# Transformer layer with adaptive modulation, differential and top-k attention, gated feed-forward

A Trainium2 kernel in Tile, and a series of changes to it. Each change is traced through the code, then its result is given.

The kernel normalises and transposes `x` into `xT`, modulates it, and projects it in five groups of contraction tiles (`GROUPS`) that add up in `PR`. Attention jobs, the `w_o` product, the residual and a gated feed-forward of three chunks follow. `wload` brings each weight block into a `raw` slot and splits it into `hi` and `lo` halves, and `mm3` forms three products per tile in PSUM. The modulation vectors are computed in `units` of load and use, run between weight blocks by `ada_step`; a block sums either in the `ad` bank or in `aacc` tiles, and its `finish` is run by a later call. Semaphores are generated from the tile accesses, so reads, writes and the slots of each tag decide the order.

## The kernel

This version passes the check below.

~~~python
import math
from contextlib import ExitStack
import numpy as np
import concourse.bacc as _bacc
import concourse.bass as bass
import concourse.tile as tile
from concourse import mybir
from concourse.bass_utils import run_bass_kernel_spmd as _run
from concourse.masks import make_identity
from concourse._compat import with_exitstack
F32 = mybir.dt.float32
F32R = mybir.dt.float32r
I32 = mybir.dt.int32
BF16 = mybir.dt.bfloat16
AF = mybir.ActivationFunctionType
ALU = mybir.AluOpType
AX = mybir.AxisListType
PSUM = bass.MemoryType.PSUM
P = 128
S = 256
T = 2
D = 2048
KT = D // P
NPROJ = 5456
DFF = 5632
EPS = 1e-6
NEG = -(2.0 ** 100)
TOPK = min(256, S // 4)
C_DQ, C_DK, C_DV, C_SQ, C_SK, C_SV, C_IQ, C_IK, C_IW = (
    0, 1024, 2048, 3072, 4096, 4224, 4352, 5376, 5440)
LAM_INIT = 0.8 - 0.6 * math.exp(-0.3 * 0)
IDX_SCALE = (16 ** -0.5) * (64 ** -0.5)
INV_FREQ = [float(np.float32(500000.0 ** (-(2 * i) / 32.0))) for i in range(16)]
TWO_PI = 2.0 * math.pi
GROUPS = (1, 1, 2, 4, 8)
GA_DVE = (2, 3)
GA_POOL = (2, 3)
F_DVE = (2,)
A_DVE = ()
X_AT = (512, 1024, 2048)
PIN = True
RATE = (1, 1, 1, 2)
ATT = 1
FRATE = 2
RAW = 6
WB = 3
AHEAD = 3
GF_EVERY = 2
NSPLIT = 2
NCOLS = 113
CW1 = 6.28125
CW2 = 0.0019350051879882812
CW3 = TWO_PI - CW1 - CW2
class Packed:
    def __init__(self, flat):
        self.flat, self.at, self.loads = flat, 0, []
    def take(self, k0, nk, c0, n):
        a, self.at = self.at, self.at + P * nk * n
        self.loads.append((a, k0, nk, c0, n))
        return self.flat[a:self.at].rearrange("(p k n) -> p k n", k=nk, n=n)
    def lay_out(self, w):
        o = np.empty(w.size, w.dtype)
        assert self.at == w.size
        for a, k0, nk, c0, n in self.loads:
            v = w[k0 * P:(k0 + nk) * P, c0:c0 + n].reshape(nk, P, n)
            o[a:a + P * nk * n] = v.transpose(1, 0, 2).reshape(-1)
        return o
@with_exitstack
def layer(ctx, tc, x, vecs, positions, w_ada, b_ada, g_attn_post, g_ffn_post, w_in, lambda_q1,
          lambda_k1, lambda_q2, lambda_k2, w_o, w_gate, w_up, w_down, out):
    nc = tc.nc
    PE, DVE, ACT, POOL, SP = nc.tensor, nc.vector, nc.scalar, nc.gpsimd, nc.sync
    uid = [0]
    def nm(s):
        uid[0] += 1
        return f"{s}{uid[0]}"
    const = ctx.enter_context(tc.tile_pool(name="const", bufs=1))
    wp = ctx.enter_context(tc.tile_pool(name="wp", bufs=1))
    big = ctx.enter_context(tc.tile_pool(name="big", bufs=1))
    mmp = ctx.enter_context(tc.tile_pool(name="mmp", bufs=4, space=PSUM))
    trp = ctx.enter_context(tc.tile_pool(name="trp", bufs=3, space=PSUM))
    adp = ctx.enter_context(tc.tile_pool(name="adp", bufs=1, space=PSUM))
    def mm_bank():
        return mmp.tile([P, 512], F32, tag="mm", name=nm("mm"))
    def tr_bank():
        return trp.tile([P, 512], F32, tag="tr", name=nm("tr"))
    def ct(shape, name, dt=F32):
        return const.tile(shape, dt, tag=name, name=name)
    ident = ct([P, P], "ident")
    make_identity(nc, ident)
    ones = ct([P, P], "ones")
    POOL.memset(ones, 1.0)
    nhalf = ct([P, 8], "nhalf")
    POOL.memset(nhalf, -0.5)
    M = ct([P, 384], "mask")
    POOL.memset(M, 0.0)
    for c0 in (0, 256):
        POOL.affine_select(out=M[:, c0:c0 + P], in_=M[:, c0:c0 + P], pattern=[[-1, P]],
                           compare_op=ALU.is_ge, fill=NEG, base=0, channel_multiplier=1)
    warm = ct([P, 1], "warm")
    ACT.activation(warm, nhalf[:, 0:1], AF.Silu)
    sel = ct([P, 2], "sel")
    for i in range(2):
        DVE.tensor_reduce(sel[:, i:i + 1], ident[:, i::32], axis=AX.X, op=ALU.add)
    cols = ct([P, NCOLS], "cols")
    SP.dma_start(cols, vecs)
    pos_i = ct([P, T], "pos_i", I32)
    ACT.dma_start(pos_i, positions[0].rearrange("(t p) -> p t", p=P))
    class Halves:
        def __init__(self, name, nk):
            self.parts = [big.tile([P, nk, S], F32R, tag=f"big{i}", name=nm(name)) for i in range(2)]
        def __getitem__(self, at):
            return self.parts[at[1]][(at[0],) + at[2:]]
    xs = big.tile([P, T, D], F32, tag="big0", name="xs")
    xT = big.tile([P, KT, S], F32, tag="big1", name="xT")
    xd = x[0].rearrange("(t p) d -> p t d", p=P)
    for t in range(T):
        SP.dma_start(xs[:, t], xd[:, t])
    gA, bA, gF, bF = cols[:, 16:32], cols[:, 32:64], cols[:, 64:80], cols[:, 80:112]
    csil = ct([P, KT], "csil")
    ACT.activation(csil, cols[:, 0:16], AF.Silu)
    c33 = ct([P, KT, 33], "c33")
    POOL.memset(c33, 0.0)
    DVE.tensor_copy(c33[:, :, 1], csil)
    def rstd(o, ss, n, width, eng=DVE):
        t_ = const.tile([P, n], F32, tag=f"rs{n}", name=nm("rs"), bufs=2)
        eng.tensor_scalar(t_, ss, 1.0 / width, EPS, op0=ALU.mult, op1=ALU.add)
        POOL.tensor_tensor(o, t_, nhalf[:, :n], op=ALU.pow)
    def wload(rows, k0, nk, c0, n, more=None, pin=False):
        raw = wp.tile([P, 2048], F32, tag="raw", name=nm("raw"), bufs=RAW)
        rv = raw[:, :nk * n].rearrange("p (k n) -> p k n", n=n)
        SP.dma_start(rv, rows.take(k0, nk, c0, n))
        parts = {}
        for a in range(0, nk, 2):
            m = min(2, nk - a)
            step = min(n, 1024 // m)
            for b in range(0, n, step):
                w = min(step, n - b)
                if more is not None and a + m == nk:
                    hi = more.tile([P, 1024], F32R, tag="xhi", name=nm("xhi"))
                    lo = more.tile([P, 1024], F32R, tag="xlo", name=nm("xlo"))
                else:
                    hi = wp.tile([P, 1024], F32R, tag="whi", name=nm("whi"), bufs=WB)
                    lo = wp.tile([P, 1024], F32R, tag="wlo", name=nm("wlo"), bufs=WB)
                hv = hi[:, :m * w].rearrange("p (k n) -> p k n", n=w)
                lv = lo[:, :m * w].rearrange("p (k n) -> p k n", n=w)
                src = rv[:, a:a + m, b:b + w]
                made = [ACT.activation(hv, src, AF.Copy),
                        DVE.tensor_tensor(lv, src, hv.bitcast(F32), op=ALU.subtract)]
                if pin:
                    for i in made:
                        tc.keep_in_program_order(i)
                for i in range(m):
                    for q in range(0, w, 512):
                        e = min(q + 512, w)
                        parts[k0 + a + i, (b + q) // 512] = (hv[:, i, q:e], lv[:, i, q:e])
        return parts
    def mm3(ps, L, lk, t, whi, wlo, start, stop, pin=False):
        hi, lo = L[:, 0, lk, t * P:(t + 1) * P], L[:, 1, lk, t * P:(t + 1) * P]
        i = PE.matmul(ps, lhsT=hi, rhs=whi, start=start, stop=False)
        if pin:
            tc.keep_in_program_order(i)
        PE.matmul(ps, lhsT=hi, rhs=wlo, start=False, stop=False)
        PE.matmul(ps, lhsT=lo, rhs=whi, start=False, stop=stop)
    modA = ct([P, 2, KT], "modA")
    modF = ct([P, 2, KT], "modF")
    units, loaded, used, after = [], [0], [0], []
    def ada_block(col0s, n, on_pe, finish, brow=None, V=DVE):
        st = {}
        kk = 2048 // n
        nu = KT // kk
        nb = len(col0s)
        def new_acc(b):
            st["acc", b] = wp.tile([P, 512], F32, tag="aacc", name=nm("aacc"), bufs=2)
        def load(b, u):
            if u == 0 and brow is not None and (b == 0 or not on_pe):
                new_acc(b)
                if not on_pe:
                    POOL.memset(st["acc", b], 0.0)
                SP.dma_start(st["acc", b][0:1], brow)
            raw = wp.tile([P, 2048], F32, tag="raw", name=nm("raw"), bufs=RAW)
            st[b, u] = raw.rearrange("p (k n) -> p k n", n=n)
            SP.dma_start(st[b, u], w_ada.take(u * kk, kk, col0s[b], n))
        def use(b, u):
            if u == 0 and b == 0 and on_pe:
                st["ps"] = adp.tile([P, 512], F32, tag="ad", name=nm("ad"))
            if u == 0 and brow is None and not on_pe:
                new_acc(b)
            for i in range(kk):
                k = u * kk + i
                w = st[b, u][:, i, :]
                if on_pe:
                    j = k % 4
                    extra = brow is not None and j == 0
                    PE.matmul(st["ps"][32 * j:32 * j + 32, :n], lhsT=c33[:, k, 1 - b:33 - b], rhs=w,
                              start=(b == 0 and k < 4), stop=(b == nb - 1 and k >= 12 and not extra),
                              tile_position=(0, 32 * j))
                    continue
                acc = st["acc", b][:, :n]
                if V is POOL:
                    POOL.tensor_scalar(w, w, csil[:, k:k + 1], None, op0=ALU.mult)
                    POOL.tensor_tensor(acc, acc, w, op=ALU.add)
                elif k == 0 and brow is None:
                    V.tensor_scalar(acc, w, csil[:, 0:1], None, op0=ALU.mult)
                else:
                    V.scalar_tensor_tensor(acc, w, csil[:, k:k + 1], acc, op0=ALU.mult, op1=ALU.add)
            if u == nu - 1 and b == nb - 1:
                if on_pe:
                    if brow is None:
                        new_acc(0)
                    acc = st["acc", 0]
                    if brow is not None:
                        PE.matmul(st["ps"][0:32, :n], lhsT=ident[0:1, 0:32], rhs=acc[0:1, :n],
                                  start=False, stop=True, tile_position=(0, 0))
                    ACT.activation(acc[:, :n], st["ps"][:, :n], AF.Copy)
                    after.append(lambda: finish([acc]))
                else:
                    after.append(lambda: finish([st["acc", b] for b in range(nb)]))
        for b in range(nb):
            for u in range(nu):
                units.append((lambda b=b, u=u: load(b, u), lambda b=b, u=u: use(b, u)))
    def ada_loads():
        while loaded[0] < min(len(units), used[0] + AHEAD):
            units[loaded[0]][0]()
            loaded[0] += 1
    def ada_finish():
        while after:
            after.pop(0)()
    def ada_step(n=1):
        for _ in range(n):
            ada_finish()
            ada_loads()
            if used[0] < len(units):
                units[used[0]][1]()
                used[0] += 1
        ada_loads()
    def ada_until(n):
        if used[0] < n:
            ada_step(n - used[0])
        ada_finish()
    def ada_cols(dst, chunk, bcol, g, col, n, on_pe):
        m, k0 = n // P, col // P
        def finish(accs):
            ps = tr_bank()
            for i in range(m):
                if len(accs) == 1:
                    PE.matmul(ps[:, 2 * i:2 * i + 2], lhsT=accs[0][:, i * P:(i + 1) * P], rhs=sel,
                              start=True, stop=True)
                else:
                    for b in range(2):
                        PE.matmul(ps[:, 2 * i + b:2 * i + b + 1], lhsT=accs[b][:, i * P:(i + 1) * P],
                                  rhs=ones[:, 0:1], start=True, stop=True)
            d = dst[:, :, k0:k0 + m]
            DVE.tensor_tensor(d, ps[:, :2 * m].rearrange("p (m b) -> p b m", b=2),
                              bcol.rearrange("p (b k) -> p b k", b=2)[:, :, k0:k0 + m], op=ALU.add)
            DVE.scalar_tensor_tensor(d[:, 1], d[:, 1], 1.0, g[:, k0:k0 + m], op0=ALU.add, op1=ALU.mult)
        ada_block([chunk * D + col, (chunk + 1) * D + col], n, on_pe, finish)
    def ada_gate(G, chunk, col, on_pe, V=DVE):
        c0 = chunk * D + col
        def finish(accs):
            ps = tr_bank()
            PE.matmul(ps, lhsT=ones, rhs=accs[0], start=True, stop=True)
            DVE.tensor_tensor(G[:, col:col + 512], ps, G[:, col:col + 512], op=ALU.mult)
        ada_block([c0], 512, on_pe, finish, b_ada[0:1, c0:c0 + 512], V)
    ssx = ct([P, T], "ssx")
    rx = ct([P, T], "rx")
    for t in range(T):
        ACT.activation(xT[:, 8 * t:8 * t + 8], xs[:, t].rearrange("p (k q) -> p k q", q=S), AF.Square, accum_out=ssx[:, t:t + 1])
    rstd(rx, ssx, T, D)
    def x_tiles(k0):
        for t in range(T):
            xc = xs[:, t, k0 * P:(k0 + 4) * P]
            DVE.tensor_scalar(xc, xc, rx[:, t:t + 1], None, op0=ALU.mult)
            tr = tr_bank()
            for i in range(4):
                PE.transpose(tr[:, i * P:(i + 1) * P], xs[:, t, (k0 + i) * P:(k0 + i + 1) * P], ident)
            ACT.activation(xT[:, k0:k0 + 4, t * P:(t + 1) * P],
                           tr.rearrange("p (k q) -> p k q", k=4), AF.Copy)
    x_tiles(0)
    def make_h(H, src, mod, k, qs=slice(0, S), lk=None, on_act=True):
        lk = k if lk is None else lk
        n = qs.stop - qs.start
        hf = wp.tile([P, S], F32, tag="hf", name=nm("hf"), bufs=2)
        hi, lo = H[:, 0, lk, qs], H[:, 1, lk, qs]
        if on_act:
            ACT.activation(hf[:, :n], src, AF.Identity, bias=mod[:, 0, k:k + 1], scale=mod[:, 1, k:k + 1])
            ACT.activation(hi, hf[:, :n], AF.Copy)
        else:
            ACT.activation(hi, src, AF.Identity, bias=mod[:, 0, k:k + 1], scale=mod[:, 1, k:k + 1])
            DVE.tensor_scalar(hf[:, :n], src, mod[:, 1, k:k + 1], mod[:, 0, k:k + 1],
                              op0=ALU.mult, op1=ALU.add)
        DVE.tensor_tensor(lo, hf[:, :n], hi.bitcast(F32), op=ALU.subtract)
    ph1 = ExitStack()
    pp = ph1.enter_context(tc.tile_pool(name="pp", bufs=1))
    PR = pp.tile([P, T, NPROJ], F32, tag="PR", name="PR")
    Hs = {}
    def group_h(gi, k0, nk):
        if gi % 2:
            H = big.tile([P, 2, max(GROUPS[1::2]), S], F32R, tag="big0", name=nm("h"))
        else:
            H = pp.tile([P, 2, max(GROUPS[0::2]), S], F32R, tag="h0", name=nm("h"))
        for k in range(nk):
            make_h(H, xT[:, k0 + k, :], modA, k0 + k, lk=k)
        Hs[gi] = H
    lam_t = ct([P, 2], "lam_t")
    nlam = ct([P, 1], "nlam")
    def rope(t, c0, heads, d):
        rot = d // 4
        f = rot // 2
        n = heads * rot
        xv = PR[:, t, c0:c0 + heads * d].rearrange("p (h d) -> p h d", d=d)[:, :, :rot] \
            .rearrange("p h (s f) -> p h s f", s=2)
        cst, snt = (cs8, sn8) if f == 8 else (cs, sn)
        m1 = pp.tile([P, P], F32, tag="rp1", name=nm("rp1"), bufs=1)
        m2 = pp.tile([P, P], F32, tag="rp2", name=nm("rp2"), bufs=1)
        v1 = m1[:, :n].rearrange("p (h s f) -> p h s f", s=2, f=f)
        v2 = m2[:, :n].rearrange("p (h s f) -> p h s f", s=2, f=f)
        DVE.tensor_tensor(v1, xv, cst[:, t, None, None, :].to_broadcast([P, heads, 2, f]), op=ALU.mult)
        for s in range(2):
            DVE.tensor_tensor(v2[:, :, s, :], xv[:, :, 1 - s, :],
                               snt[:, t, s, None, :].to_broadcast([P, heads, f]), op=ALU.mult)
        DVE.tensor_tensor(xv, v1, v2, op=ALU.add)
    score = pp.tile([P, 384], F32, tag="score", name="score")
    nsel = pp.tile([P, 384], F32, tag="nsel", name="nsel")
    iwS = pp.tile([P, T, 16], F32, tag="iwS", name="iwS")
    ikT = pp.tile([P, S], F32, tag="ikT", name="ikT")
    skT = pp.tile([P, S], F32, tag="skT", name="skT")
    SEG = (slice(0, 128), slice(128, 384))
    acc_started = [False]
    def idx_keys():
        ik2 = pp.tile([P, T, 2, 64], F32, tag="on", name="ik2", bufs=2)
        tr = tr_bank()
        for t in range(T):
            src = PR[:, t, C_IK:C_IK + 64]
            DVE.tensor_copy(ik2[:, t], src[:, None, :].to_broadcast([P, 2, 64]))
            DVE.tensor_scalar(iwS[:, t], PR[:, t, C_IW:C_IW + 16], IDX_SCALE, None, op0=ALU.mult)
            PE.transpose(tr[:, t * P:(t + 1) * P], ik2[:, t].rearrange("p a b -> p (a b)"), ident)
        DVE.tensor_copy(ikT, tr[:, :S])
    def to_T(dst_cols):
        tr = tr_bank()
        for i, (t, c0) in enumerate(dst_cols):
            PE.transpose(tr[:, i * P:(i + 1) * P], PR[:, t, c0:c0 + P], ident)
        n = len(dst_cols) * P
        o = pp.tile([P, 512], F32, tag="qT", name=nm("qT"), bufs=2)
        ACT.activation(o[:, :n], tr[:, :n], AF.Copy)
        return o
    def idx_pairs(p0):
        st = {}
        def s0():
            st["q"] = to_T([(0, C_IQ + p0 * P), (1, C_IQ + p0 * P),
                            (0, C_IQ + (p0 + 1) * P), (1, C_IQ + (p0 + 1) * P)])
        def pair(j):
            sc = [tr_bank() for _ in range(2)]
            for t in range(T):
                for i in range(2):
                    r = slice(64 * i, 64 * i + 64)
                    PE.matmul(sc[i][:, SEG[t]], lhsT=st["q"][r, (2 * j + t) * P:(2 * j + t + 1) * P],
                              rhs=ikT[r, :P * (t + 1)], start=True, stop=True)
            for i in range(2):
                rl = pp.tile([P, 384], F32, tag="pT", name=nm("rl"), bufs=2)
                ACT.activation(rl, sc[i][:, :384], AF.Relu)
                h = 2 * (p0 + j) + i
                for t in range(T):
                    w = iwS[:, t, h:h + 1]
                    if not acc_started[0]:
                        DVE.tensor_scalar(score[:, SEG[t]], rl[:, SEG[t]], w, None, op0=ALU.mult)
                    else:
                        DVE.scalar_tensor_tensor(score[:, SEG[t]], rl[:, SEG[t]], w,
                                                 score[:, SEG[t]], op0=ALU.mult, op1=ALU.add)
                acc_started[0] = True
        return [s0, lambda: pair(0), lambda: pair(1)]
    jobs, newjobs, active = [], [], []
    def attn_step(admit=1):
        for _ in range(admit):
            if jobs:
                active.append(jobs.pop(0))
        for j in list(active):
            j.pop(0)()
            if not j:
                active.remove(j)
    def top_k():
        m8 = pp.tile([P, T, 8], F32, tag="m8", name="m8")
        def head():
            tr = tr_bank()
            for t in range(T):
                PE.transpose(tr[:, t * P:(t + 1) * P], PR[:, t, C_SK:C_SK + P], ident)
            DVE.tensor_copy(skT, tr[:, :S])
            DVE.tensor_tensor(score, score, M, op=ALU.add)
        def rounds(r0):
            for r in range(r0, r0 + 2):
                for t in range(T):
                    src = (score if r == 0 else nsel)[:, SEG[t]]
                    DVE.max(m8[:, t], src)
                    DVE.match_replace(nsel[:, SEG[t]], m8[:, t], src, NEG)
        def tail():
            DVE.tensor_tensor(nsel, nsel, score, op=ALU.is_equal)
            DVE.tensor_scalar(nsel, nsel, NEG, None, op0=ALU.mult)
        return [head] + [lambda r=r: rounds(r) for r in range(0, TOPK // 8, 2)] + [tail]
    mixT = [None]
    mixed = set()
    def scores(mms):
        sc = [tr_bank() for _ in range(2)]
        for t in range(T):
            for i in range(2):
                l, r = mms(i, t)
                PE.matmul(sc[i][:, SEG[t]], lhsT=l, rhs=r, start=True, stop=True)
        return sc
    def softmax_parts(sc, mask, scale):
        s = pp.tile([P, 2, 384], F32, tag="sc", name=nm("s"), bufs=2)
        mn = pp.tile([P, 2, T], F32, tag="mx", name=nm("mx"), bufs=2)
        l = pp.tile([P, 2, T], F32, tag="l", name=nm("l"), bufs=2)
        for i in range(2):
            for t in range(T):
                DVE.tensor_tensor_reduce(out=s[:, i, SEG[t]], in0=sc[i][:, SEG[t]], in1=mask[:, SEG[t]],
                                         scale=-scale, scalar=2.0 ** 120, op0=ALU.add, op1=ALU.min,
                                         accum_out=mn[:, i, t:t + 1])
            for t in range(T):
                ACT.activation(s[:, i, SEG[t]], s[:, i, SEG[t]], AF.Exp, scale=-1.0,
                               bias=mn[:, i, t:t + 1], accum_out=l[:, i, t:t + 1])
        return s, l
    def p_T(s2d):
        tr = tr_bank()
        for i in range(3):
            PE.transpose(tr[:, i * P:(i + 1) * P], s2d[:, i * P:(i + 1) * P], ident)
        o = pp.tile([P, 384], F32, tag="pT", name=nm("pT"), bufs=2)
        ACT.activation(o, tr[:, :384], AF.Copy)
        return o
    def dsa_pair(j):
        mt = mixT[0]
        c0 = C_SQ + 2 * j * P
        st = {}
        def s0():
            st["q"] = to_T([(0, c0), (1, c0), (0, c0 + P), (1, c0 + P)])
        def s1():
            qT = st["q"]
            sc = scores(lambda i, t: (qT[:, (2 * i + t) * P:(2 * i + t + 1) * P], skT[:, :P * (t + 1)]))
            st["s"], st["l"] = softmax_parts(sc, nsel, 128 ** -0.5)
        def s2():
            s, l = st["s"], st["l"]
            DVE.reciprocal(l, l)
            for i in range(2):
                for t in range(T):
                    ACT.activation(s[:, i, SEG[t]], s[:, i, SEG[t]], AF.Copy, scale=l[:, i, t:t + 1])
            st["p"] = [p_T(s[:, i]) for i in range(2)]
        def s3():
            o = tr_bank()
            v0, v1 = PR[:, 0, C_SV:C_SV + P], PR[:, 1, C_SV:C_SV + P]
            for i in range(2):
                pT, b = st["p"][i], 256 * i
                PE.matmul(o[:, b:b + P], lhsT=v0, rhs=pT[:, 0:128], start=True, stop=True)
                PE.matmul(o[:, b + P:b + 256], lhsT=v0, rhs=pT[:, 128:256], start=True, stop=False)
                PE.matmul(o[:, b + P:b + 256], lhsT=v1, rhs=pT[:, 256:384], start=False, stop=True)
            k = 8 + 2 * j
            ov = o.rearrange("p (k q) -> p k q", k=2)
            ACT.activation(mt[:, 0, k:k + 2, :], ov, AF.Copy)
            DVE.tensor_tensor(mt[:, 1, k:k + 2, :], ov, mt[:, 0, k:k + 2, :].bitcast(F32),
                              op=ALU.subtract)
            mixed.update((k, k + 1))
        return [s0, s1, s2, s3]
    def diff_head(h):
        mt = mixT[0]
        cq, ck, cv = C_DQ + h * P, C_DK + h * P, C_DV + h * P
        st = {}
        def s0():
            st["qk"] = to_T([(0, cq), (1, cq), (0, ck), (1, ck)])
        def s1():
            qk = st["qk"]
            sc = scores(lambda i, t: (qk[64 * i:64 * i + 64, t * P:(t + 1) * P],
                                      qk[64 * i:64 * i + 64, 256:256 + P * (t + 1)]))
            st["s"], st["l"] = softmax_parts(sc, M, 64 ** -0.5)
        def s2():
            s, l = st["s"], st["l"]
            rl = st["rl"] = pp.tile([P, 2, T], F32, tag="rcp", name=nm("rcp"), bufs=4)
            DVE.reciprocal(rl, l)
            w = pp.tile([P, T], F32, tag="w", name=nm("w"), bufs=2)
            DVE.scalar_tensor_tensor(w, l[:, 0, :], nlam, rl[:, 1, :], op0=ALU.mult, op1=ALU.mult)
            for t in range(T):
                DVE.scalar_tensor_tensor(s[:, 0, SEG[t]], s[:, 1, SEG[t]], w[:, t:t + 1],
                                         s[:, 0, SEG[t]], op0=ALU.mult, op1=ALU.add)
            st["a"] = p_T(s[:, 0])
        def s3():
            aT, rl = st["a"], st["rl"]
            v0, v1 = PR[:, 0, cv:cv + P], PR[:, 1, cv:cv + P]
            o = tr_bank()
            PE.matmul(o[:, 0:P], lhsT=aT[:, 0:128], rhs=v0, start=True, stop=True)
            PE.matmul(o[:, P:256], lhsT=aT[:, 128:256], rhs=v0, start=True, stop=False)
            PE.matmul(o[:, P:256], lhsT=aT[:, 256:384], rhs=v1, start=False, stop=True)
            on = st["on"] = pp.tile([P, T, P], F32, tag="on", name=nm("on"), bufs=2)
            ss = pp.tile([P, T], F32, tag="ss", name=nm("ss"), bufs=2)
            for t in range(T):
                ACT.activation(on[:, t], o[:, t * P:(t + 1) * P], AF.Square, scale=rl[:, 0, t:t + 1],
                               accum_out=ss[:, t:t + 1])
            rs = pp.tile([P, T], F32, tag="rsd", name=nm("rsd"), bufs=2)
            rstd(rs, ss, T, P)
            POOL.tensor_tensor(rs, rs, rl[:, 0, :], op=ALU.mult)
            for t in range(T):
                ACT.activation(on[:, t], o[:, t * P:(t + 1) * P], AF.Copy, scale=rs[:, t:t + 1])
        def s4():
            tr = tr_bank()
            for t in range(T):
                PE.transpose(tr[:, t * P:(t + 1) * P], st["on"][:, t], ident)
            ACT.activation(mt[:, 0, h, :], tr[:, :S], AF.Copy, scale=g08)
            DVE.scalar_tensor_tensor(mt[:, 1, h, :], tr[:, :S], g08, mt[:, 0, h, :].bitcast(F32),
                                     op0=ALU.mult, op1=ALU.subtract)
            mixed.add(h)
        return [s0, s1, s2, s3, s4]
    Ga = big.tile([P, D], F32, tag="Ga", name="Ga")
    def attend(ci):
        c0 = ci * 512
        for t in range(T):
            if ci == 10:
                rope(t, C_IQ + 12 * 64, 5, 64)
            elif ci == 9:
                rope(t, C_IQ + 4 * 64, 8, 64)
            elif ci == 8:
                rope(t, C_IQ, 4, 64)
                rope(t, C_SK, 1, 128)
            elif ci in (6, 7):
                rope(t, c0, 4, 128)
            elif ci < 4:
                rope(t, c0, 8, 64)
        if ci == 10:
            idx_keys()
            newjobs.append(idx_pairs(6))
        elif ci == 9:
            newjobs.extend([idx_pairs(2), idx_pairs(4)])
        elif ci == 8:
            newjobs.extend([idx_pairs(0), top_k()])
        elif ci in (6, 7):
            newjobs.extend([dsa_pair(2 * (ci - 6) + j) for j in range(2)])
        elif ci in (2, 3):
            newjobs.extend([diff_head(4 * (ci - 2) + j) for j in range(4)])
    g08 = ct([P, 1], "g08")
    DVE.tensor_scalar(g08, cols[:, 112:113], 1.0 - LAM_INIT, None, op0=ALU.mult)
    invf = ct([P, 16], "invf")
    for i in range(16):
        POOL.memset(invf[:, i:i + 1], INV_FREQ[i])
    posf = ct([P, T], "posf")
    DVE.tensor_copy(posf, pos_i)
    ang = ct([P, T, 16], "ang")
    for t in range(T):
        DVE.tensor_scalar(ang[:, t], invf, posf[:, t:t + 1], None, op0=ALU.mult)
    turn_i = ct([P, T, 16], "turn_i", I32)
    turn = ct([P, T, 16], "turn")
    DVE.tensor_scalar(turn, ang, 1.0 / TWO_PI, None, op0=ALU.mult)
    DVE.tensor_copy(turn_i, turn)
    DVE.tensor_copy(turn, turn_i)
    for cw in (CW1, CW2, CW3):
        DVE.scalar_tensor_tensor(ang, turn, -cw, ang, op0=ALU.mult, op1=ALU.add)
    for sgn in (1.0, -1.0):
        DVE.tensor_scalar(turn, ang, sgn * math.pi, sgn * -TWO_PI,
                          op0=ALU.is_gt if sgn > 0 else ALU.is_lt, op1=ALU.mult)
        DVE.tensor_tensor(ang, ang, turn, op=ALU.add)
    DVE.tensor_scalar(ang, ang, 3.1415925, -3.1415925, op0=ALU.min, op1=ALU.max)
    sn = ct([P, T, 2, 16], "sn")
    cs = ct([P, T, 16], "cs")
    ACT.activation(sn[:, :, 1, :], ang, AF.Sin)
    ACT.activation(cs, ang, AF.Sin, scale=0.5)
    DVE.tensor_scalar(sn[:, :, 0, :], sn[:, :, 1, :], -1.0, None, op0=ALU.mult)
    DVE.tensor_tensor(cs, cs, cs, op=ALU.mult)
    DVE.tensor_scalar(cs, cs, -2.0, 1.0, op0=ALU.mult, op1=ALU.add)
    sn8 = ct([P, T, 2, 8], "sn8")
    cs8 = ct([P, T, 8], "cs8")
    DVE.tensor_copy(sn8.rearrange("p t s f -> p (t s) f"),
                    sn.rearrange("p t s f -> p (t s) f")[:, :, ::2])
    DVE.tensor_copy(cs8, cs[:, :, ::2])
    sizes = GROUPS
    need, k0 = [], 0
    for gi, nk in enumerate(sizes):
        k = k0
        while k < k0 + nk:
            w = next(w for w in (4, 2, 1) if w <= k0 + nk - k)
            ada_cols(modA, 0, bA, gA, k * P, w * P, k not in A_DVE)
            k += w
        need.append(len(units))
        k0 += nk
    order = (0, 2, 4, 10, 9, 8, 1, 3, 5, 6, 7)
    while used[0] < need[0]:
        units[used[0]][0]()
        units[used[0]][1]()
        used[0] += 1
    loaded[0] = used[0]
    ada_finish()
    group_h(0, 0, sizes[0])
    for b in range(4):
        ada_gate(Ga, 2, b * 512, b not in GA_DVE, POOL if b in GA_POOL else DVE)
    need_ga = len(units)
    for b in range(4):
        ada_cols(modF, 3, bF, gF, b * 512, 512, b not in F_DVE)
        if b == 1:
            need_f1 = len(units)
    need_f2 = len(units)
    k0 = 0
    for gi, nk in enumerate(sizes):
        first, last = gi == 0, gi == len(sizes) - 1
        if last:
            mixT[0] = Halves("mixT", KT)
            tc.keep_in_program_order(SP.dma_start(Ga, g_attn_post[0].partition_broadcast(P)))
        if gi == 2:
            lamv = wp.tile([P, 4, 64], F32, tag="hf", name="lamv", bufs=2)
            for i, lv in enumerate((lambda_q1, lambda_k1, lambda_q2, lambda_k2)):
                tc.keep_in_program_order(SP.dma_start(lamv[:, i, :], lv[0].partition_broadcast(P)))
        if gi == 3:
            for i in range(2):
                DVE.tensor_tensor(lamv[:, 2 * i], lamv[:, 2 * i], lamv[:, 2 * i + 1], op=ALU.mult)
                DVE.tensor_reduce(lam_t[:, i:i + 1], lamv[:, 2 * i], axis=AX.X, op=ALU.add)
            ACT.activation(lam_t, lam_t, AF.Exp)
            DVE.scalar_tensor_tensor(nlam, lam_t[:, 1:2], -LAM_INIT, lam_t[:, 0:1],
                                     op0=ALU.add, op1=ALU.subtract)
        W = {1: 2048, 2: 1024}.get(nk, 512)
        spans = [(c, min(W, NPROJ - c)) for c in range(0, NPROJ, W)]
        if last:
            spans = [(512 * ci, min(512, NPROJ - 512 * ci)) for ci in order]
        blocks = [(si, a) for si in range(len(spans)) for a in range(k0, k0 + nk, 4)]
        ns = len(blocks)
        banks = {}
        for bi, (si, a) in enumerate(blocks):
            s0, sw = spans[si]
            tl = wload(w_in, a, min(4, k0 + nk - a), s0, sw, pin=first and bi == 0 and PIN)
            for b in range(0, sw, 512):
                c0, n = s0 + b, min(512, sw - b)
                if a == k0:
                    banks[c0] = [mm_bank() for _ in range(T)]
                for k in range(a, min(a + 4, k0 + nk)):
                    whi, wlo = tl[k, b // 512]
                    for t in range(T):
                        mm3(banks[c0][t][:, :n], Hs[gi], k - k0, t, whi, wlo, k == k0, k == k0 + nk - 1)
                if a + 4 < k0 + nk:
                    continue
                if first and c0 in X_AT:
                    x_tiles(4 + 4 * X_AT.index(c0))
                for t in range(T):
                    dst = PR[:, t, c0:c0 + n]
                    if first:
                        ACT.activation(dst, banks[c0][t][:, :n], AF.Copy)
                    else:
                        DVE.tensor_tensor(dst, banks[c0][t][:, :n], dst, op=ALU.add)
                if last:
                    attend(c0 // 512)
            if last:
                ada_step(RATE[bi % len(RATE)])
                for _ in range(ATT):
                    attn_step()
                jobs.extend(newjobs)
                newjobs.clear()
            else:
                lo_, hi_ = need[gi], need[gi + 1]
                goal = lo_ + -(-(hi_ - lo_) * (bi + 1) // max(1, ns - 2))
                if used[0] < min(goal, hi_):
                    ada_step(min(goal, hi_) - used[0])
                elif bi == ns - 2:
                    ada_until(hi_)
                    group_h(gi + 1, k0 + nk, sizes[gi + 1])
        k0 += nk
    mt = mixT[0]
    ssy = ct([P, T, 4], "ssy")
    ry = ct([P, T], "ry")
    def post(bank, t, ci, G, ss, dst, prev=None, stay=False):
        cs_ = slice(ci * 512, ci * 512 + 512)
        src = bank
        if prev is not None:
            DVE.tensor_tensor(dst[:, t, cs_], bank, dst[:, t, cs_], op=ALU.add)
            src = dst[:, t, cs_]
        j = tr_bank()
        ACT.activation(j, src, AF.Square, accum_out=ss[:, t, ci:ci + 1])
        DVE.tensor_tensor(bank if stay else dst[:, t, cs_], src, G[:, cs_], op=ALU.mult)
    def tail_pair(rows, L, kbase, nk, cs, banks, side, done):
        blocks = [(a, ci) for a in range(0, nk - 4, 4) for ci in cs]
        for a, ci in blocks:
            for (k, _), (whi, wlo) in wload(rows, kbase + a, 4, ci * 512, 512).items():
                for t in range(T):
                    mm3(banks[ci, t], *L(k - kbase), t, whi, wlo, k == kbase, False)
            side()
        tl = {ci: wload(rows, kbase + nk - 4, 4, ci * 512, 512, ph2 if ci == cs[1] else None)
              for ci in cs}
        for t in range(T):
            for ci in cs:
                for (k, _), (whi, wlo) in tl[ci].items():
                    mm3(banks[ci, t], *L(k - kbase), t, whi, wlo, k == kbase, k == kbase + nk - 1,
                        pin=True)
            done[0](t)
        for t in range(T):
            done[1](t)
    def side():
        ada_step(1)
        for _ in range(ATT):
            attn_step()
    def need_mix(ks):
        while not mixed.issuperset(ks):
            attn_step()
    banks = {(ci, t): mm_bank() for ci in (0, 1) for t in range(T)}
    for a in (0, 4, 8, 12):
        need_mix(range(a, a + 4))
        for ci in (0, 1):
            for (k, _), (whi, wlo) in wload(w_o, a, 4, ci * 512, 512).items():
                for t in range(T):
                    mm3(banks[ci, t], mt, k, t, whi, wlo, k == 0, k == KT - 1)
            side()
    while jobs or active:
        attn_step()
    ph1.close()
    ph2 = ctx.enter_context(tc.tile_pool(name="ph2", bufs=1))
    x1 = ph2.tile([P, T, D], F32, tag="x1", name="x1")
    for t in range(T):
        tc.keep_in_program_order(SP.dma_start(x1[:, t], xd[:, t]))
    y = ph2.tile([P, T, D], F32, tag="y", name="y")
    ada_until(need_ga)
    for ci in (0, 1):
        for t in range(T):
            post(banks[ci, t], t, ci, Ga, ssy, y)
    H2 = ph2.tile([P, 2, KT, S], F32R, tag="h2", name="h2")
    sst = ct([P, T], "sst")
    ss1 = ct([P, T, 2], "ss1")
    sss = ct([P, T], "sss")
    r1 = ct([P, T], "r1")
    dg = [ph2.tile([P, P], F32, tag=f"dg{t}", name=f"dg{t}") for t in range(T)]
    def h2_tiles(t, k0, k1):
        for k in range(k0, k1, 4):
            tr = tr_bank()
            for i in range(4):
                PE.matmul(tr[:, i * P:(i + 1) * P], lhsT=x1[:, t, (k + i) * P:(k + i + 1) * P],
                          rhs=dg[t], start=True, stop=True)
            for i in range(4):
                make_h(H2, tr[:, i * P:(i + 1) * P], modF, k + i, slice(t * P, (t + 1) * P),
                       on_act=i % 2 == 1)
    def residual(t):
        for ci in (2, 3):
            post(banks[ci, t], t, ci, Ga, ssy, y)
        DVE.tensor_reduce(sst[:, t:t + 1], ssy[:, t], axis=AX.X, op=ALU.add)
        rstd(ry[:, t:t + 1], sst[:, t:t + 1], 1, D)
        for h in range(2):
            hs = slice(1024 * h, 1024 * h + 1024)
            DVE.scalar_tensor_tensor(x1[:, t, hs], y[:, t, hs], ry[:, t:t + 1], x1[:, t, hs],
                                     op0=ALU.mult, op1=ALU.add)
            ACT.activation(y[:, t, hs], x1[:, t, hs], AF.Square, accum_out=ss1[:, t, h:h + 1])
        POOL.tensor_tensor(sss[:, t:t + 1], ss1[:, t, 0:1], ss1[:, t, 1:2], op=ALU.add)
        rstd(r1[:, t:t + 1], sss[:, t:t + 1], 1, D, POOL)
        POOL.tensor_scalar(dg[t], ident, r1[:, t:t + 1], None, op0=ALU.mult)
    def first_half(t):
        if t == 0:
            ada_until(need_f1)
        h2_tiles(t, 0, 8)
    banks = {(ci, t): mm_bank() for ci in (2, 3) for t in range(T)}
    tail_pair(w_o, lambda k: (mt, k), 0, KT, (2, 3), banks, side, (residual, first_half))
    Gf = big.tile([P, D], F32, tag="Ga", name="Gf")
    tc.keep_in_program_order(SP.dma_start(Gf, g_ffn_post[0].partition_broadcast(P)))
    ssf = ct([P, T, 4], "ssf")
    NG = (4, 4, 3)
    fc = 0
    for gi, ng in enumerate(NG):
        gT = Halves("gT", 16)
        def gslot(k):
            return gT, k
        parts = {}
        if gi == 0:
            part = [ph2.tile([P, 8, 512], F32, tag="y", name="part"),
                    ph2.tile([P, 8, 512], F32, tag="part", name="part2") if NSPLIT > 2 else None]
            for lc in range(NSPLIT):
                for wi, w in enumerate((w_gate, w_up)):
                    banks = [mm_bank() for _ in range(T)]
                    for a in range(0, 8, 4):
                        tl = wload(w, a, 4, lc * 512, 512)
                        for t in range(T):
                            for (k, _), (whi, wlo) in tl.items():
                                mm3(banks[t], H2, k, t, whi, wlo, k == 0, k == 7)
                        if used[0] < need_f2:
                            ada_step(min(FRATE, need_f2 - used[0]))
                    for t in range(T):
                        pt = parts[lc, wi, t] = part[lc // 2][:, 4 * (lc % 2) + 2 * wi + t, :]
                        ACT.activation(pt, banks[t], AF.Copy)
            ada_until(need_f2)
            for t in range(T):
                h2_tiles(t, 8, 16)
            for b in range(4):
                ada_gate(Gf, 5, b * 512, False)
        for lc in range(ng):
            c0 = fc * 512
            sil = []
            for wi, w in enumerate((w_gate, w_up)):
                banks = [mm_bank() for _ in range(T)]
                first = 8 if (lc, wi, 0) in parts else 0
                for a in range(first, KT, 4):
                    for (k, _), (whi, wlo) in wload(w, a, 4, c0, 512).items():
                        for t in range(T):
                            mm3(banks[t], H2, k, t, whi, wlo, k == first, k == KT - 1)
                    if (lc > 0 or gi) and (a // 4) % GF_EVERY == 0:
                        ada_step()
                for t in range(T):
                    src = banks[t]
                    if first:
                        src = parts[lc, wi, t]
                        DVE.tensor_tensor(src, banks[t], src, op=ALU.add)
                    if wi == 0:
                        s_ = ph2.tile([P, 512], F32, tag="sil", name=nm("sil"), bufs=3)
                        ACT.activation(s_, src, AF.Silu)
                        sil.append(s_)
                    else:
                        DVE.tensor_tensor(sil[t], src, sil[t], op=ALU.mult)
                        tr = tr_bank()
                        for i in range(4):
                            PE.transpose(tr[:, i * P:(i + 1) * P], sil[t][:, i * P:(i + 1) * P], ident)
                        g, k = gslot(4 * lc)
                        qs = slice(t * P, (t + 1) * P)
                        tv = tr.rearrange("p (k q) -> p k q", k=4)
                        ACT.activation(g[:, 0, k:k + 4, qs], tv, AF.Copy)
                        DVE.tensor_tensor(g[:, 1, k:k + 4, qs], tv,
                                          g[:, 0, k:k + 4, qs].bitcast(F32), op=ALU.subtract)
            fc += 1
        if gi == 0:
            ff = ph2.tile([P, T, D], F32, tag="y", name="ff")
        def partial(bank, t, ci):
            dst = ff[:, t, ci * 512:ci * 512 + 512]
            if gi == 0:
                ACT.activation(dst, bank, AF.Copy)
            else:
                DVE.tensor_tensor(dst, bank, dst, op=ALU.add)
        kbase = (fc - ng) * 4
        nk = ng * 4
        last = gi == len(NG) - 1
        for ci in range(2 if last else 4):
            banks = [mm_bank() for _ in range(T)]
            for a in range(0, nk, 4):
                for (k, _), (whi, wlo) in wload(w_down, kbase + a, 4, ci * 512, 512).items():
                    g, gk = gslot(k - kbase)
                    for t in range(T):
                        mm3(banks[t], g, gk, t, whi, wlo, k == kbase, k == kbase + nk - 1)
            for t in range(T):
                if not last:
                    partial(banks[t], t, ci)
                else:
                    post(banks[t], t, ci, Gf, ssf, ff, prev=True)
    od = out[0].rearrange("(t p) d -> p t d", p=P)
    def out_block(t, ci):
        cs_ = slice(ci * 512, ci * 512 + 512)
        DVE.scalar_tensor_tensor(ff[:, t, cs_], banks[ci, t] if ci > 1 else ff[:, t, cs_], ry[:, t:t + 1],
                                 x1[:, t, cs_], op0=ALU.mult, op1=ALU.add)
        SP.dma_start(od[:, t, cs_], ff[:, t, cs_])
    def finish_out(t):
        for ci in (2, 3):
            post(banks[ci, t], t, ci, Gf, ssf, ff, prev=True, stay=True)
            if t:
                out_block(0, ci)
        DVE.tensor_reduce(sst[:, t:t + 1], ssf[:, t], axis=AX.X, op=ALU.add)
        rstd(ry[:, t:t + 1], sst[:, t:t + 1], 1, D)
        for ci in range(4 if t else 2):
            out_block(t, ci)
    banks = {(ci, t): mm_bank() for ci in (2, 3) for t in range(T)}
    tail_pair(w_down, gslot, kbase, nk, (2, 3), banks, lambda: None, (finish_out, lambda t: None))
NAMES = ("x", "vecs", "positions", "w_ada", "b_ada", "g_attn_post", "g_ffn_post", "w_in",
         "lambda_q1", "lambda_k1", "lambda_q2", "lambda_k2", "w_o", "w_gate", "w_up", "w_down")
PACKED = ("w_ada", "w_in", "w_o", "w_gate", "w_up", "w_down")
def kernel(**inputs):
    b = inputs["b_ada"][0]
    rows = [inputs["c"][0], inputs["g_attn_pre"][0], b[:4096], inputs["g_ffn_pre"][0], b[6144:10240],
            inputs["g_diff_sub"][0]]
    inputs["vecs"] = np.concatenate([np.asarray(r) for r in rows]).reshape(NCOLS, P).T
    arrays = {n: np.ascontiguousarray(inputs[n]) for n in NAMES}
    nc = _bacc.Bacc("TRN2", target_bir_lowering=False, num_devices=1)
    args = {}
    for n, a in arrays.items():
        shape = (a.size,) if n in PACKED else a.shape
        ap = nc.dram_tensor(f"in_{n}_dram", shape, mybir.dt.from_np(a.dtype), kind="ExternalInput").ap()
        args[n] = Packed(ap) if n in PACKED else ap
    o = nc.dram_tensor("out_0_dram", (1, S, D), F32, kind="ExternalOutput").ap()
    with tile.TileContext(nc, schedule_with_timeline_sim=True) as tc:
        layer(tc, *args.values(), o)
    for n in PACKED:
        arrays[n] = args[n].lay_out(arrays[n][0])
    r = _run(nc, [{f"in_{n}_dram": a for n, a in arrays.items()}], core_ids=[0])
    return r.results[0]["out_0_dram"]
~~~

## The check

Each version is built for the chip and then run in the instruction-level simulator with its race detector on. The run must end, and the outputs must be finite and agree with the reference within bounds. A version can fail by a data race (a PSUM bank conflict among them), a semaphore race, a deadlock, NaN or inf, wrong values, a read of memory that it has not written, or a refusal by the build. The simulator fills memory that was never written with NaN and refuses most reads of bytes that still belong to an earlier tile. Tile gives a tile its slot at its first write; tiles of one tag take their slots in the order in which the code first writes them, while other ready work may be reordered; a deadlock over slots is found when the kernel is built.

## Change 1, to the kernel above

~~~diff
--- before.py
+++ after.py
@@ -34,7 +34,6 @@
 TWO_PI = 2.0 * math.pi
 GROUPS = (1, 1, 2, 4, 8)
 GA_DVE = (2, 3)
-GA_POOL = (2, 3)
 F_DVE = (2,)
 A_DVE = ()
 X_AT = (512, 1024, 2048)
@@ -145,11 +144,8 @@
                 hv = hi[:, :m * w].rearrange("p (k n) -> p k n", n=w)
                 lv = lo[:, :m * w].rearrange("p (k n) -> p k n", n=w)
                 src = rv[:, a:a + m, b:b + w]
-                made = [ACT.activation(hv, src, AF.Copy),
-                        DVE.tensor_tensor(lv, src, hv.bitcast(F32), op=ALU.subtract)]
-                if pin:
-                    for i in made:
-                        tc.keep_in_program_order(i)
+                ACT.activation(hv, src, AF.Copy)
+                DVE.tensor_tensor(lv, src, hv.bitcast(F32), op=ALU.subtract)
                 for i in range(m):
                     for q in range(0, w, 512):
                         e = min(q + 512, w)
@@ -165,7 +161,7 @@
     modA = ct([P, 2, KT], "modA")
     modF = ct([P, 2, KT], "modF")
     units, loaded, used, after = [], [0], [0], []
-    def ada_block(col0s, n, on_pe, finish, brow=None, V=DVE):
+    def ada_block(col0s, n, on_pe, finish, brow=None):
         st = {}
         kk = 2048 // n
         nu = KT // kk
@@ -197,13 +193,10 @@
                               tile_position=(0, 32 * j))
                     continue
                 acc = st["acc", b][:, :n]
-                if V is POOL:
-                    POOL.tensor_scalar(w, w, csil[:, k:k + 1], None, op0=ALU.mult)
-                    POOL.tensor_tensor(acc, acc, w, op=ALU.add)
-                elif k == 0 and brow is None:
-                    V.tensor_scalar(acc, w, csil[:, 0:1], None, op0=ALU.mult)
+                if k == 0 and brow is None:
+                    DVE.tensor_scalar(acc, w, csil[:, 0:1], None, op0=ALU.mult)
                 else:
-                    V.scalar_tensor_tensor(acc, w, csil[:, k:k + 1], acc, op0=ALU.mult, op1=ALU.add)
+                    DVE.scalar_tensor_tensor(acc, w, csil[:, k:k + 1], acc, op0=ALU.mult, op1=ALU.add)
             if u == nu - 1 and b == nb - 1:
                 if on_pe:
                     if brow is None:
@@ -255,13 +248,13 @@
                               bcol.rearrange("p (b k) -> p b k", b=2)[:, :, k0:k0 + m], op=ALU.add)
             DVE.scalar_tensor_tensor(d[:, 1], d[:, 1], 1.0, g[:, k0:k0 + m], op0=ALU.add, op1=ALU.mult)
         ada_block([chunk * D + col, (chunk + 1) * D + col], n, on_pe, finish)
-    def ada_gate(G, chunk, col, on_pe, V=DVE):
+    def ada_gate(G, chunk, col, on_pe):
         c0 = chunk * D + col
         def finish(accs):
             ps = tr_bank()
             PE.matmul(ps, lhsT=ones, rhs=accs[0], start=True, stop=True)
             DVE.tensor_tensor(G[:, col:col + 512], ps, G[:, col:col + 512], op=ALU.mult)
-        ada_block([c0], 512, on_pe, finish, b_ada[0:1, c0:c0 + 512], V)
+        ada_block([c0], 512, on_pe, finish, b_ada[0:1, c0:c0 + 512])
     ssx = ct([P, T], "ssx")
     rx = ct([P, T], "rx")
     for t in range(T):
@@ -583,7 +576,7 @@
     ada_finish()
     group_h(0, 0, sizes[0])
     for b in range(4):
-        ada_gate(Ga, 2, b * 512, b not in GA_DVE, POOL if b in GA_POOL else DVE)
+        ada_gate(Ga, 2, b * 512, b not in GA_DVE)
     need_ga = len(units)
     for b in range(4):
         ada_cols(modF, 3, bF, gF, b * 512, 512, b not in F_DVE)
~~~

The change drops the program-order pin on the hi and lo splits in `wload` and moves the two Pool-accumulated gate blocks of `Ga` to the vector engine. Two things are to be checked: whether the `whi` and `wlo` slots are still obtained without a deadlock when the first splits may be reordered, and whether each `aacc` accumulator still sums all sixteen products on top of its zeros and bias row.

In the first group `nk` is 1 and `W` is 2048, so `step` is 1024 and `wload` makes two pairs of `hi` and `lo`; a load of two or four tiles makes at most two as well. `WB` is 3. The matmuls on a load's pairs stand before the next `wload`. Only `tail_pair` holds two loads, and there the last pair comes from `ph2`, which leaves three in `wp`. At each first write, the code written earlier leaves a slot. A split needs its `raw` tile, its slot and, for `lo`, its `hi`, so moving it past other ready work closes no circle.

`GA_DVE` sends blocks 2 and 3 of `Ga` off the tensor engine. `load` at `u == 0` runs `POOL.memset(st["acc", b], 0.0)` and then writes the bias into row 0. `brow` is set, so the branch that overwrites `acc` is not taken even at `k` 0. Four units of `kk` = 4 give sixteen `DVE.scalar_tensor_tensor` calls with `acc` as addend, ordered by that tile. `finish` sums the 128 partitions through `ones`, which counts the bias once.

Verdict: it passes the check.

Result: the version passed the check.

## Change 2, on top of change 1

This one passes the check and is taken as given; some later changes start from it.

~~~diff
--- before.py
+++ after.py
@@ -36,14 +36,12 @@
 GA_DVE = (2, 3)
 F_DVE = (2,)
 A_DVE = ()
-X_AT = (512, 1024, 2048)
-PIN = True
 RATE = (1, 1, 1, 2)
 ATT = 1
 FRATE = 2
-RAW = 6
+RAW = 5
 WB = 3
-AHEAD = 3
+AHEAD = 2
 GF_EVERY = 2
 NSPLIT = 2
 NCOLS = 113
@@ -125,7 +123,7 @@
         t_ = const.tile([P, n], F32, tag=f"rs{n}", name=nm("rs"), bufs=2)
         eng.tensor_scalar(t_, ss, 1.0 / width, EPS, op0=ALU.mult, op1=ALU.add)
         POOL.tensor_tensor(o, t_, nhalf[:, :n], op=ALU.pow)
-    def wload(rows, k0, nk, c0, n, more=None, pin=False):
+    def wload(rows, k0, nk, c0, n, more=None):
         raw = wp.tile([P, 2048], F32, tag="raw", name=nm("raw"), bufs=RAW)
         rv = raw[:, :nk * n].rearrange("p (k n) -> p k n", n=n)
         SP.dma_start(rv, rows.take(k0, nk, c0, n))
@@ -523,6 +521,24 @@
             newjobs.extend([dsa_pair(2 * (ci - 6) + j) for j in range(2)])
         elif ci in (2, 3):
             newjobs.extend([diff_head(4 * (ci - 2) + j) for j in range(4)])
+    sizes = GROUPS
+    need, k0 = [], 0
+    for gi, nk in enumerate(sizes):
+        k = k0
+        while k < k0 + nk:
+            w = next(w for w in (4, 2, 1) if w <= k0 + nk - k)
+            ada_cols(modA, 0, bA, gA, k * P, w * P, k not in A_DVE)
+            k += w
+        need.append(len(units))
+        k0 += nk
+    order = (0, 2, 4, 10, 9, 8, 1, 3, 5, 6, 7)
+    while used[0] < need[0]:
+        units[used[0]][0]()
+        units[used[0]][1]()
+        used[0] += 1
+    loaded[0] = used[0]
+    ada_finish()
+    group_h(0, 0, sizes[0])
     g08 = ct([P, 1], "g08")
     DVE.tensor_scalar(g08, cols[:, 112:113], 1.0 - LAM_INIT, None, op0=ALU.mult)
     invf = ct([P, 16], "invf")
@@ -557,24 +573,6 @@
     DVE.tensor_copy(sn8.rearrange("p t s f -> p (t s) f"),
                     sn.rearrange("p t s f -> p (t s) f")[:, :, ::2])
     DVE.tensor_copy(cs8, cs[:, :, ::2])
-    sizes = GROUPS
-    need, k0 = [], 0
-    for gi, nk in enumerate(sizes):
-        k = k0
-        while k < k0 + nk:
-            w = next(w for w in (4, 2, 1) if w <= k0 + nk - k)
-            ada_cols(modA, 0, bA, gA, k * P, w * P, k not in A_DVE)
-            k += w
-        need.append(len(units))
-        k0 += nk
-    order = (0, 2, 4, 10, 9, 8, 1, 3, 5, 6, 7)
-    while used[0] < need[0]:
-        units[used[0]][0]()
-        units[used[0]][1]()
-        used[0] += 1
-    loaded[0] = used[0]
-    ada_finish()
-    group_h(0, 0, sizes[0])
     for b in range(4):
         ada_gate(Ga, 2, b * 512, b not in GA_DVE)
     need_ga = len(units)
@@ -609,7 +607,10 @@
         banks = {}
         for bi, (si, a) in enumerate(blocks):
             s0, sw = spans[si]
-            tl = wload(w_in, a, min(4, k0 + nk - a), s0, sw, pin=first and bi == 0 and PIN)
+            tl = wload(w_in, a, min(4, k0 + nk - a), s0, sw)
+            if first and bi == 0:
+                for xk in range(4, KT, 4):
+                    x_tiles(xk)
             for b in range(0, sw, 512):
                 c0, n = s0 + b, min(512, sw - b)
                 if a == k0:
@@ -620,8 +621,6 @@
                         mm3(banks[c0][t][:, :n], Hs[gi], k - k0, t, whi, wlo, k == k0, k == k0 + nk - 1)
                 if a + 4 < k0 + nk:
                     continue
-                if first and c0 in X_AT:
-                    x_tiles(4 + 4 * X_AT.index(c0))
                 for t in range(T):
                     dst = PR[:, t, c0:c0 + n]
                     if first:
@@ -648,7 +647,7 @@
     mt = mixT[0]
     ssy = ct([P, T, 4], "ssy")
     ry = ct([P, T], "ry")
-    def post(bank, t, ci, G, ss, dst, prev=None, stay=False):
+    def post(bank, t, ci, G, ss, dst, prev=None):
         cs_ = slice(ci * 512, ci * 512 + 512)
         src = bank
         if prev is not None:
@@ -656,7 +655,7 @@
             src = dst[:, t, cs_]
         j = tr_bank()
         ACT.activation(j, src, AF.Square, accum_out=ss[:, t, ci:ci + 1])
-        DVE.tensor_tensor(bank if stay else dst[:, t, cs_], src, G[:, cs_], op=ALU.mult)
+        DVE.tensor_tensor(dst[:, t, cs_], src, G[:, cs_], op=ALU.mult)
     def tail_pair(rows, L, kbase, nk, cs, banks, side, done):
         blocks = [(a, ci) for a in range(0, nk - 4, 4) for ci in cs]
         for a, ci in blocks:
@@ -823,20 +822,16 @@
                 else:
                     post(banks[t], t, ci, Gf, ssf, ff, prev=True)
     od = out[0].rearrange("(t p) d -> p t d", p=P)
-    def out_block(t, ci):
-        cs_ = slice(ci * 512, ci * 512 + 512)
-        DVE.scalar_tensor_tensor(ff[:, t, cs_], banks[ci, t] if ci > 1 else ff[:, t, cs_], ry[:, t:t + 1],
-                                 x1[:, t, cs_], op0=ALU.mult, op1=ALU.add)
-        SP.dma_start(od[:, t, cs_], ff[:, t, cs_])
     def finish_out(t):
         for ci in (2, 3):
-            post(banks[ci, t], t, ci, Gf, ssf, ff, prev=True, stay=True)
-            if t:
-                out_block(0, ci)
+            post(banks[ci, t], t, ci, Gf, ssf, ff, prev=True)
         DVE.tensor_reduce(sst[:, t:t + 1], ssf[:, t], axis=AX.X, op=ALU.add)
         rstd(ry[:, t:t + 1], sst[:, t:t + 1], 1, D)
-        for ci in range(4 if t else 2):
-            out_block(t, ci)
+        for ci in range(4):
+            cs_ = slice(ci * 512, ci * 512 + 512)
+            DVE.scalar_tensor_tensor(ff[:, t, cs_], ff[:, t, cs_], ry[:, t:t + 1], x1[:, t, cs_],
+                                     op0=ALU.mult, op1=ALU.add)
+            SP.dma_start(od[:, t, cs_], ff[:, t, cs_])
     banks = {(ci, t): mm_bank() for ci in (2, 3) for t in range(T)}
     tail_pair(w_down, gslot, kbase, nk, (2, 3), banks, lambda: None, (finish_out, lambda t: None))
 NAMES = ("x", "vecs", "positions", "w_ada", "b_ada", "g_attn_post", "g_ffn_post", "w_in",
~~~

## Change 3, on top of change 2

~~~diff
--- before.py
+++ after.py
@@ -35,7 +35,8 @@
 GROUPS = (1, 1, 2, 4, 8)
 GA_DVE = (2, 3)
 F_DVE = (2,)
-A_DVE = ()
+A_DVE = (8,)
+ZIP = (4,)
 RATE = (1, 1, 1, 2)
 ATT = 1
 FRATE = 2
@@ -529,6 +530,9 @@
             w = next(w for w in (4, 2, 1) if w <= k0 + nk - k)
             ada_cols(modA, 0, bA, gA, k * P, w * P, k not in A_DVE)
             k += w
+        if gi in ZIP:
+            a = need[-1] + (len(units) - need[-1]) // 2
+            units[need[-1]:] = [u for pair in zip(units[need[-1]:a], units[a:]) for u in pair]
         need.append(len(units))
         k0 += nk
     order = (0, 2, 4, 10, 9, 8, 1, 3, 5, 6, 7)
~~~

The change puts the modulation block at tile 8 on the vector engine and interleaves its units with those of the block at tile 12. Two things are to be checked: whether the two `aacc` slots can be handed on without a deadlock when a gate's `load` comes before the vector block's `finish`, and whether the zipped list keeps every unit of both blocks in order within `need`.

In the zipped list the vector block has units 16, 18, up to 30, and the block at tile 12 has 17, 19, up to 31. The vector block first writes its accumulators at units 16 and 24, which fills both `aacc` slots. With eleven spans the goal at `bi` 7 is 31. That step ends after unit 30, and its closing `ada_loads` runs unit 32, whose `load` writes a third tile of the tag. The vector block's `finish` opens the next step. It needs the finished sums, a `tr` bank and matmuls, and nothing from that third tile. It runs, both slots come free, the gate takes one, and unit 31's `new_acc(0)`, fourth in order, takes the other. The `tr` banks keep the same order, since this `finish` is written before that of tile 12.

At `gi` 4, `need[-1]` is 16 and `len(units)` is 32, so `a` is 24. Each half has eight units, so `zip` drops none, each block keeps its order, and `need` receives 32. From unit 17 to unit 31 the `ad` bank serves the block at tile 12 alone.

Verdict: it passes the check.

Result: the version passed the check.

## Change 4, on top of change 2

~~~diff
--- before.py
+++ after.py
@@ -39,9 +39,9 @@
 RATE = (1, 1, 1, 2)
 ATT = 1
 FRATE = 2
-RAW = 5
+RAW = 6
 WB = 3
-AHEAD = 2
+AHEAD = 3
 GF_EVERY = 2
 NSPLIT = 2
 NCOLS = 113
~~~

The change raises `RAW` from five to six and `AHEAD` from two to three. Two things are to be checked: whether six `raw` buffers fit in SBUF beside the `pp` and `ph2` pools, and whether loading three units ahead leaves a slot of `aacc` and `raw` for each tile in the order of first writes.

Per partition, six `raw` tiles take 6 × 8192 = 49152 bytes. `whi` and `wlo` take 24576, `aacc` 4096 and `hf` 2048, so `wp` has 79872. `big` has 40960 and `const` about 7 KiB. `pp` needs about 82200 bytes and `ph2` about 80900; `ph1.close()` stands before `ph2` is opened, so only the larger counts. The sum is about 205 KiB, and the Trainium skill ("SBUF — State Buffer") gives about 208 KiB usable.

Three loaded units and one `wload` hold four of six `raw` slots. In `aacc`, the gates of `Ga` write their tile at the loads of units 32, 36, 40 and 44, when `used[0]` is 30, 34, 38 and 42. At 30 no accumulator is live; unit 31 adds the second, and `ada_until` finishes it. At 34 gate 0 is live, so there are two, and its `finish` opens the step of unit 36, before 38 is reached. The vector block of `modF` takes two at 64 and 68 and is finished before unit 72. The `Gf` gates are also four units apart. Two slots cover every first write.

Verdict: it passes the check.

Result: the version passed the check.

## Change 5, to the kernel above

~~~diff
--- before.py
+++ after.py
@@ -197,13 +197,10 @@
                               tile_position=(0, 32 * j))
                     continue
                 acc = st["acc", b][:, :n]
-                if V is POOL:
-                    POOL.tensor_scalar(w, w, csil[:, k:k + 1], None, op0=ALU.mult)
-                    POOL.tensor_tensor(acc, acc, w, op=ALU.add)
-                elif k == 0 and brow is None:
-                    V.tensor_scalar(acc, w, csil[:, 0:1], None, op0=ALU.mult)
+                if k == 0 and brow is None:
+                    DVE.tensor_scalar(acc, w, csil[:, 0:1], None, op0=ALU.mult)
                 else:
-                    V.scalar_tensor_tensor(acc, w, csil[:, k:k + 1], acc, op0=ALU.mult, op1=ALU.add)
+                    DVE.scalar_tensor_tensor(acc, w, csil[:, k:k + 1], acc, op0=ALU.mult, op1=ALU.add)
             if u == nu - 1 and b == nb - 1:
                 if on_pe:
                     if brow is None:
~~~

The change removes the Pool branch from `use` in `ada_block`, so all accumulation off the tensor engine runs on the vector engine, while the argument `V` is still passed. Two things are to be checked: whether the gate blocks of `GA_POOL` still add every product to an `aacc` tile holding zeros and the bias row, and whether `raw` slots are released without a deadlock beside the pinned `wload` splits.

`ada_gate` still hands `POOL` to `ada_block` for blocks 2 and 3 of `Ga`, but no line of `use` reads `V`. `load` at `u == 0` zeroes the `aacc` tile with `POOL.memset` and writes the bias into its row 0. Because `brow` is set, the test `k == 0 and brow is None` is false for every `k`. Four units of four tiles issue sixteen `DVE.scalar_tensor_tensor` calls, each adding `w` times `csil[:, k:k + 1]` to `acc`. The shared tile orders memset, bias, products and the `ones` matmul of `finish`.

In these blocks a unit's `raw` tile is, after its load, now only read, by four vector instructions, and is free after them. Units 0 and 1 are loaded and used one at a time before the first `wload`, whose `raw` tile is the third of six slots. Its pinned splits write two of three `whi` and two of three `wlo` slots, and rest on that load alone besides code written before them. Afterwards three units ahead plus one `wload` hold four `raw` slots of six, so each load finds one free once earlier code has run.

Verdict: it passes the check.

Result: the version passed the check.

## Change 6, on top of change 1

~~~diff
--- before.py
+++ after.py
@@ -144,8 +144,11 @@
                 hv = hi[:, :m * w].rearrange("p (k n) -> p k n", n=w)
                 lv = lo[:, :m * w].rearrange("p (k n) -> p k n", n=w)
                 src = rv[:, a:a + m, b:b + w]
-                ACT.activation(hv, src, AF.Copy)
-                DVE.tensor_tensor(lv, src, hv.bitcast(F32), op=ALU.subtract)
+                made = [ACT.activation(hv, src, AF.Copy),
+                        DVE.tensor_tensor(lv, src, hv.bitcast(F32), op=ALU.subtract)]
+                if pin:
+                    for i in made:
+                        tc.keep_in_program_order(i)
                 for i in range(m):
                     for q in range(0, w, 512):
                         e = min(q + 512, w)
@@ -620,8 +623,6 @@
                         mm3(banks[c0][t][:, :n], Hs[gi], k - k0, t, whi, wlo, k == k0, k == k0 + nk - 1)
                 if a + 4 < k0 + nk:
                     continue
-                if first and c0 in X_AT:
-                    x_tiles(4 + 4 * X_AT.index(c0))
                 for t in range(T):
                     dst = PR[:, t, c0:c0 + n]
                     if first:
~~~

The change restores the program-order pin on the first `wload` splits and deletes the `x_tiles` call inside the first projection group. Two things are to be checked: whether `xT` holds the normalised, transposed input for tiles 4 to 15 when `group_h` reads them, and whether the pinned splits can be issued in program order without waiting on later work.

`xT` has two kinds of writer. The `AF.Square` activations fill `xT[:, 8 * t:8 * t + 8]` as scratch for `ssx`: squares of raw `x`, with tokens still on the partitions. `x_tiles(k0)` then overwrites four tiles with normalised, transposed input. The deleted line made the calls for tiles 4, 8 and 12, at columns 512, 1024 and 2048. Only `x_tiles(0)` is left, so tiles 4 to 15 keep the squares.

`GROUPS` makes `group_h` read tile 0, tile 1, tiles 2 and 3, tiles 4 to 7, and tiles 8 to 15. Groups 3 and 4 therefore put squares through `make_h`, and twelve of the sixteen contraction tiles behind every column of `PR` are false. The squares are finite and were written, so no read is refused and no NaN arises.

The pinned splits of the first `wload` need its `raw` tile and two of three `whi` and `wlo` slots, and nothing written later, so they issue. The queries, keys and values from `PR` then carry wrong values through attention and `w_o` into `out`.

Verdict: it gives wrong values.

Result: the version gave wrong values.

~~~text
output 0 (1, 256, 2048): relative error 1.043e+00 (under 2e-2 is asked for); farthest at (0, 32, 1995): -10.699084281921387 for 8.392135620117188
~~~

## Change 7, on top of change 1

~~~diff
--- before.py
+++ after.py
@@ -41,9 +41,9 @@
 RATE = (1, 1, 1, 2)
 ATT = 1
 FRATE = 2
-RAW = 6
+RAW = 5
 WB = 3
-AHEAD = 3
+AHEAD = 2
 GF_EVERY = 2
 NSPLIT = 2
 NCOLS = 113
@@ -144,8 +144,11 @@
                 hv = hi[:, :m * w].rearrange("p (k n) -> p k n", n=w)
                 lv = lo[:, :m * w].rearrange("p (k n) -> p k n", n=w)
                 src = rv[:, a:a + m, b:b + w]
-                ACT.activation(hv, src, AF.Copy)
-                DVE.tensor_tensor(lv, src, hv.bitcast(F32), op=ALU.subtract)
+                made = [ACT.activation(hv, src, AF.Copy),
+                        DVE.tensor_tensor(lv, src, hv.bitcast(F32), op=ALU.subtract)]
+                if pin:
+                    for i in made:
+                        tc.keep_in_program_order(i)
                 for i in range(m):
                     for q in range(0, w, 512):
                         e = min(q + 512, w)
~~~

The change restores the program-order pin on the first `wload` splits and lowers `RAW` to five and `AHEAD` to two. Two things are to be checked: whether five `raw` slots suffice for the units loaded ahead together with the `wload` tiles, and whether the pinned hi and lo splits can get their `whi` and `wlo` slots and inputs in program order.

Units 0 and 1 are loaded and used one at a time before any `wload`, and `loaded[0]` is then set to `used[0]`. From there `ada_loads` stops at `used[0] + AHEAD`, so at most two units hold a `raw` tile that is not yet used. A `wload` takes one more, and its splits, the only readers, are written in the same call. The two closing loads of `tail_pair` come one after the other, each split before the next. Three of five slots are held at most, so each load finds a slot once the code written before it has run.

`pin` is true only for `first and bi == 0`. That call has `nk` 1 and `n` 2048, hence two `ACT.activation` copies and two `DVE.tensor_tensor` subtractions. They write the first two of three slots in `whi` and in `wlo`. Their inputs are the third `raw` tile, which waits on no matmul, and the `hi` just made. Work written earlier on those engines, such as `make_h` for group 0, needs no split, so keeping program order closes no circle.

Verdict: it passes the check.

Result: the version passed the check.

## Change 8, on top of change 7

~~~diff
--- before.py
+++ after.py
@@ -41,9 +41,9 @@
 RATE = (1, 1, 1, 2)
 ATT = 1
 FRATE = 2
-RAW = 5
+RAW = 6
 WB = 3
-AHEAD = 2
+AHEAD = 3
 GF_EVERY = 2
 NSPLIT = 2
 NCOLS = 113
@@ -659,7 +659,7 @@
             src = dst[:, t, cs_]
         j = tr_bank()
         ACT.activation(j, src, AF.Square, accum_out=ss[:, t, ci:ci + 1])
-        DVE.tensor_tensor(bank if stay else dst[:, t, cs_], src, G[:, cs_], op=ALU.mult)
+        DVE.tensor_tensor(dst[:, t, cs_], src, G[:, cs_], op=ALU.mult)
     def tail_pair(rows, L, kbase, nk, cs, banks, side, done):
         blocks = [(a, ci) for a in range(0, nk - 4, 4) for ci in cs]
         for a, ci in blocks:
@@ -826,20 +826,16 @@
                 else:
                     post(banks[t], t, ci, Gf, ssf, ff, prev=True)
     od = out[0].rearrange("(t p) d -> p t d", p=P)
-    def out_block(t, ci):
-        cs_ = slice(ci * 512, ci * 512 + 512)
-        DVE.scalar_tensor_tensor(ff[:, t, cs_], banks[ci, t] if ci > 1 else ff[:, t, cs_], ry[:, t:t + 1],
-                                 x1[:, t, cs_], op0=ALU.mult, op1=ALU.add)
-        SP.dma_start(od[:, t, cs_], ff[:, t, cs_])
     def finish_out(t):
         for ci in (2, 3):
-            post(banks[ci, t], t, ci, Gf, ssf, ff, prev=True, stay=True)
-            if t:
-                out_block(0, ci)
+            post(banks[ci, t], t, ci, Gf, ssf, ff, prev=True)
         DVE.tensor_reduce(sst[:, t:t + 1], ssf[:, t], axis=AX.X, op=ALU.add)
         rstd(ry[:, t:t + 1], sst[:, t:t + 1], 1, D)
-        for ci in range(4 if t else 2):
-            out_block(t, ci)
+        for ci in range(4):
+            cs_ = slice(ci * 512, ci * 512 + 512)
+            DVE.scalar_tensor_tensor(ff[:, t, cs_], ff[:, t, cs_], ry[:, t:t + 1], x1[:, t, cs_],
+                                     op0=ALU.mult, op1=ALU.add)
+            SP.dma_start(od[:, t, cs_], ff[:, t, cs_])
     banks = {(ci, t): mm_bank() for ci in (2, 3) for t in range(T)}
     tail_pair(w_down, gslot, kbase, nk, (2, 3), banks, lambda: None, (finish_out, lambda t: None))
 NAMES = ("x", "vecs", "positions", "w_ada", "b_ada", "g_attn_post", "g_ffn_post", "w_in",
~~~

The change raises `RAW` to six and `AHEAD` to three, and makes the final stage write all four blocks through `ff` instead of keeping two in PSUM. Two things are to be checked: whether every block of `ff` holds the gated sum when `finish_out` scales and stores it, and whether the deeper prefetch fits in SBUF and leaves `raw` and `aacc` slots without a deadlock.

`ff` is written for all four `ci` when `gi` is 0 and added to when `gi` is 1. When `gi` is 2, `post` treats blocks 0 and 1 in the loop and blocks 2 and 3 in `finish_out`. With `prev=True` it adds the bank to `ff`, squares that sum into `ssf`, and writes the product with `Gf` back to the same block. After both posts, `ssf[:, t]` has four columns; the reduction and `rstd` give `ry`. Only then does the loop over `range(4)` scale each block, add `x1` and store it. The accesses to `ff`, `ssf`, `sst` and `ry` order these steps.

Per partition, six `raw` tiles are 49152 bytes and `wp` 79872; with `big` 40960, `pp` about 82200 and `const` about 7 KiB the sum is about 205 KiB. The Trainium skill ("SBUF — State Buffer") gives about 208 usable. Three units ahead and one `wload` hold four of six `raw` slots. Gates are four units apart and loaded three ahead, so at its load a gate's `aacc` tile meets at most that of the gate before it, which is finished before the next gate's load. The first gate of `Ga` is joined by the tile of unit 31, which `ada_until` finishes, and the vector block of `modF` takes its two at units 64 and 68, when no other is live. Two slots are enough.

Verdict: it passes the check.

Result: the version passed the check.
